# A change to a kernel

A Trainium2 kernel in raw Bass. Each change is traced through the code before it is run; then its result is given, and at the end why.

## The inputs

From the reference program:

~~~python
D_MODEL = 1024
BATCH = 1
SEQ = 256
DEPTH = 2
GRID_W = 64
CTX_LEN = 256
ATTN_HEADS = 4
ATTN_HEAD_DIM = 64
ATTN_V_DIM = 2 * ATTN_HEAD_DIM
ATTN_WIDTH = ATTN_HEADS * ATTN_V_DIM
CONV_WIDTH = D_MODEL // 4
CONV_K = 3
POOL_WIDTH = D_MODEL // 4
POOL_WINDOWS = (2, 4, 8, 16)
POOL_GROUPS = len(POOL_WINDOWS)
POOL_GROUP_DIM = POOL_WIDTH // POOL_GROUPS
MIX_WIDTH = ATTN_WIDTH + CONV_WIDTH + POOL_WIDTH
D_FF = 2816
ROPE_BASE = 10000.0
Q_BLOCK = 128
N_MOD = 9
EPS = 1e-6
COL_SIZES = (ATTN_WIDTH, ATTN_WIDTH, ATTN_WIDTH, CONV_WIDTH, CONV_WIDTH, CONV_WIDTH, POOL_WIDTH)
COL_SPLITS = tuple(int(v) for v in np.cumsum(COL_SIZES)[:-1])
IN_COLS = sum(COL_SIZES)
kernel_name = "hymba_diffattn_conv_pool_macaron_dit"
_drawn_inputs = setup_inputs
def setup_inputs(seed: int = 0) -> dict:
    key = jax.random.key(seed)
    ks = jax.random.split(key, 20)
    def n(k, shape, s):
        return jax.random.normal(k, shape, jnp.float32) * s
    return {
        "x": n(ks[0], (BATCH, SEQ, D_MODEL), 1.0),
        "c": n(ks[1], (BATCH, D_MODEL), 1.0),
        "ctx": n(ks[2], (BATCH, CTX_LEN, D_MODEL), 1.0),
        "c_ctx": n(ks[3], (D_MODEL,), 1.0),
        "norm_w": 1.0 + n(ks[4], (DEPTH, 3, D_MODEL), 0.1),
        "w_mod": n(ks[5], (DEPTH, D_MODEL, N_MOD * D_MODEL), 0.5 * D_MODEL ** -0.5),
        "b_mod": n(ks[6], (DEPTH, N_MOD * D_MODEL), 0.02),
        "ffn1_w_gu": n(ks[7], (DEPTH, D_MODEL, 2 * D_FF), D_MODEL ** -0.5),
        "ffn1_w_down": n(ks[8], (DEPTH, D_FF, D_MODEL), D_FF ** -0.5),
        "ffn2_w_gu": n(ks[9], (DEPTH, D_MODEL, 2 * D_FF), D_MODEL ** -0.5),
        "ffn2_w_down": n(ks[10], (DEPTH, D_FF, D_MODEL), D_FF ** -0.5),
        "w_in": n(ks[11], (DEPTH, D_MODEL, IN_COLS), D_MODEL ** -0.5),
        "w_out": n(ks[12], (DEPTH, MIX_WIDTH, D_MODEL), MIX_WIDTH ** -0.5),
        "q_norm_w": 1.0 + n(ks[13], (DEPTH, ATTN_HEAD_DIM), 0.1),
        "k_norm_w": 1.0 + n(ks[14], (DEPTH, ATTN_HEAD_DIM), 0.1),
        "lambda_qk": n(ks[15], (DEPTH, 4, ATTN_HEAD_DIM), 0.1),
        "subln_w": 1.0 + n(ks[16], (DEPTH, ATTN_V_DIM), 0.1),
        "conv_w": n(ks[17], (DEPTH, CONV_K, CONV_WIDTH), CONV_K ** -0.5),
        "pool_w": n(ks[18], (DEPTH, POOL_GROUPS, POOL_GROUP_DIM, POOL_GROUP_DIM), POOL_GROUP_DIM ** -0.5),
        "pool_scale": 1.0 + n(ks[19], (DEPTH, POOL_WIDTH), 0.1),
    }
def setup_inputs(seed=0):
    import zlib
    import numpy as np
    out = dict(_drawn_inputs(seed))
    spreads = {}
    factors = {'q_norm_w': 5.227, 'k_norm_w': 5.438, 'lambda_qk': 8.0, 'pool_scale': 3.214}
    for name, (base, spread) in spreads.items():
        noise = np.random.default_rng([zlib.crc32(name.encode()), seed]).standard_normal(out[name].shape)
        drawn = base * np.exp(spread * noise) if base else spread * noise
        out[name] = __import__('jax').numpy.asarray(drawn.astype(out[name].dtype))
    for name, factor in factors.items():
        out[name] = (out[name] * factor).astype(out[name].dtype)
    return out
~~~

## The kernel

This version passes the check below. Parts that the changes do not touch are left out, as marked.

~~~python
import math
from contextlib import ExitStack
import numpy as np
import concourse.bass as bass
from concourse import mybir
from concourse.alu_op_type import AluOpType as ALU
F32, F32R = mybir.dt.float32, mybir.dt.float32r
ACT = mybir.ActivationFunctionType
AX = mybir.AxisListType
P = 128
D = 1024
DC = D // P
S = 256
T = 2 * S
DEPTH = 2
F_FF = 2816
FC = F_FF // P
H = 4
DH = 64
# ... lines 20 to 25 left out
TILES = 8
BLK = TILES * P
RING = 5
SPL = 4
GU = 2 * FC
DN = FC
HALF = DN // 2
# ... lines 33 to 35 left out
OQ = CQ + CB
# ... lines 37 to 39 left out
FFN = GU + DN
MIX = VB + QKB + CB + OB
PER_LAYER = 2 * FFN + MIX
# ... lines 43 to 48 stand in the diff
STATS_BEHIND = ({3: (1,), 4: (2,), 5: (), 6: (5,), 7: (6,)}, {3: (1,), 4: (2,), 5: (), 6: (4,), 7: (6,)})
NORM_FROM, WIDE_FROM = 3, 18
START_UNITS = 4
X_PARTS = 4
WARM = 9
# ... lines 54 to 63 stand in the diff
STAT_BANK = (4, 3, 4, 3, 3, 4)
OUT_BANKS = ((4, 5, 6, 7), (0, 1, 2, 3))
TAIL = 4
# ... lines 67 to 80 left out
def program(nc, wstream, wmod, cols, x_t, out):
    with ExitStack() as ctx:
        def sb(name, shape, dt=F32):
            return ctx.enter_context(nc.sbuf_tensor(name, shape, dt))
        def sem(name):
            return ctx.enter_context(nc.semaphore(name))
        cb = sb("cb", [P, 2, D])
        ring = ExitStack()
        raw = ring.enter_context(nc.sbuf_tensor("raw", [P, RING, BLK], F32))
        ring.close()
        wlo = sb("wlo", [P, RING, TILES, P], F32R)
        whi = sb("whi", [P, SPL, TILES, P], F32R)
        h = sb("h", [P, DC, T])
        xh = sb("xh", [P, DC, T], F32R)
        xl = sb("xl", [P, DC, T], F32R)
        xh32 = xh[:, :, :].bitcast(F32)
# ... lines 97 to 110 left out
        products = shared_a[:, 0:D]
        sq = shared_a[:, 0:2 * T].rearrange("p (a t) -> p a t", a=2)
        ssq = shared_a[:, 2 * T:3 * T]
        shared_b = sb("shared_b", [P, 4 * T])
        sil = shared_b[:, 0:2 * T].rearrange("p (a t) -> p a t", a=2)
        af = shared_b[:, 2 * T:4 * T].rearrange("p (a t) -> p a t", a=2)
        lnv = shared_b[:, 0:T]
        rstd = shared_b[:, T:2 * T]
        xt = shared_b[:, 2 * T:4 * T].rearrange("p (a t) -> p a t", a=4)
# ... lines 120 to 131 stand in the diff
        lamk = wm0_place.enter_context(nc.sbuf_tensor("lamk", [P, NLAM], F32))
        lamt = wm0_place.enter_context(nc.sbuf_tensor("lamt", [P, 2, DH], F32))
        wm0_place.close()
        heads_low = ExitStack()
        kql = heads_low.enter_context(nc.sbuf_tensor("kql", [P, 8, T], F32R))
        heads_low.close()
        kq = sb("kq", [P, 8, T])
        vt = sb("vt", [P, 4, T])
        fifth = ExitStack()
        fifth.enter_context(nc.sbuf_tensor("five", [P, 5, T], F32))
# ... lines 142 to 159 left out
        of = sb("of", [P, 4, H, P])
# ... lines 161 to 171 left out
        ps = ctx.enter_context(nc.psum_tensor("ps", [P, 8, T], F32))
# ... lines 173 to 178 left out
        raw_in = [sem(f"raw_in{i}") for i in range(RING)]
        hi_done = sem("hi_done")
        lo_done = sem("lo_done")
        block_done = sem("block_done")
# ... lines 183 to 206 left out
        silu_done = sem("silu_done")
        mul_done = sem("mul_done")
        ah_done = sem("ah_done")
        al_done = sem("al_done")
# ... lines 211 to 256 left out
        ha_lo = sem("ha_lo")
        gu_scaled = sem("gu_scaled")
        srow_done = sem("srow_done")
# ... lines 260 to 265 stand in the diff
            return T if m < 5 else S
        def normed(d):
            return cx[:, 4 + d // 2, d % 2 * S:d % 2 * S + S]
# ... lines 269 to 316 left out
        def value_copied(t):
            return (6, 5, 4, 7).index(4 + t)
        def idle_bank(p):
# ... lines 320 to 325 stand in the diff
        lam_init = [0.8 - 0.6 * math.exp(-0.3 * l) for l in range(DEPTH)]
        block = ctx.enter_context(nc.Block())
        @block.sync
        def _(sp):
# ... lines 330 to 333 left out
            def load(n):
                sp.dma_start(raw[:, n % RING, :], wstream[n]).then_inc(raw_in[n % RING], 16)
# ... lines 336 to 352 left out
            for n in range(RING, NB):
                sp.wait_ge(block_done, n - RING + 1)
# ... lines 355 to 360 left out
        def _(pool):
            u0 = START_UNITS * PAIRS
            pool.wait_ge(wm0_in[DC - 1], 16)
            for c in range(2):
                pool.dma_start(wm[:, c, :, :].rearrange("p a n -> p (a n)"), wmod[u0 + c]).then_inc(wm_in[c], 16)
            def loads(a, b):
                with pool.Fori(a, b) as i:
                    for c in range(2):
                        pool.wait_ge(wm_used, i * 2 + (c - 1 - u0))
# ... lines 370 to 380 left out
            def conv_pool_low(l):
                w = ntile(l)
                for k, c in enumerate(TAIL_CHUNKS[:4]):
# ... lines 384 to 386 left out
                    pool.tensor_tensor(xl[:, c, 0:w], cx[:, c, 0:w], xh32[:, c, 0:w], ALU.subtract)\
                        .then_inc(cl_done, 1)
            after_mix = (LATE_UNIT + 1) * PAIRS // 2 + 1
            loads(u0 // 2 + 1, after_mix)
            zeros(0)
            conv_pool_low(0)
            loads(after_mix, UNITS * PAIRS // 2)
            zeros(1)
# ... lines 395 to 400 stand in the diff
                    act.wait_ge(block_done, n - SPL + 1)
                act.activation(whi[:, n % SPL, :, :].rearrange("p a b -> p (a b)"), raw[:, n % RING, :], ACT.Copy)\
                    .then_inc(hi_done, 1)
            def split_next(n):
                if n + SPL < NB:
                    split(n + SPL)
            def silu(f, j, n0, w):
                act.wait_ge(block_done, n0 + 2 * j + 2)
# ... lines 409 to 438 stand in the diff
                if f == 0:
                    act.wait_ge(lam_red, 1)
                    act.activation(lamc[:, :, 2:4], lamc[:, :, 0:2], ACT.Exp).then_inc(lam_exp, 1)
                nd = n0 + GU + HALF
                for b in range(HALF - TAIL):
                    split_next(nd + b)
                boundary(m + 1, nd + HALF)
            def high_last(d):
                act.wait_ge(h_done, h_count(4, d, 0))
                act.activation(xh_last[:, d, 0:S], h[:, d, 0:S], ACT.Identity, scale=acol[:, 5, d, 0:1]).then_inc(ha_hi, 1)
            def ffn_last():
                f, w = 3, S
                F0 = FC * f
                n0 = PER_LAYER + FFN + MIX
# ... lines 453 to 459 stand in the diff
                            .then_inc(xn_hi, 1)
                    b = 2 * j % 4
                    act.wait_ge(block_done, n0 + 2 * j + 2)
                    if j >= 2:
                        act.wait_ge(mul_done, F0 + j - 1)
                    if 2 * j < WIDE_FROM:
                        act.activation(srow[:, j % 2, :, 0:1], ps[:, b:b + 2, S:S + 1], ACT.Copy)\
                            .then_inc(srow_done, 1)
                    else:
                        act.activation(low_products(j), ps[:, b:b + 2, S:T], ACT.Copy).then_inc(srow_done, 1)
                    split_next(n0 + 2 * j + 1)
                    act.wait_ge(gu_scaled, j + 1)
                    act.wait_ge(mul_done, F0 + j - 1)
                    if 2 * j < WIDE_FROM:
                        act.wait_ge(srow_done, j + 1)
                        act.activation(sil[:, j % 2, 0:w], gu_last[:, 0, :], ACT.Silu, bias=srow[:, j % 2, 0, 0:1])\
# ... lines 476 to 482 stand in the diff
                act.preload_act_table_set("natural_log_exp_and_others")
            def square(m, d, s=None):
# ... lines 485 to 502 left out
            def high(m, s, d):
# ... lines 504 to 525 left out
            def mixer(l):
# ... lines 527 to 541 left out
                def head_high(b):
                    act.wait_ge(qk_ready, 8 * l + b + 1)
                    act.activation(kq_high(b)[:, 0:wid(b)], kq[:, b, 0:wid(b)], ACT.Copy).then_inc(kq_hi, 1)
                for b in range(QKB):
                    split_next(n0 + b)
                    act.wait_ge(block_done, n0 + b + 1)
                    act.activation(kq[:, b, 0:wid(b)], ps[:, b % 4, 0:wid(b)], ACT.Copy).then_inc(evac, 1)
# ... lines 549 to 580 left out
                def conv_out(j):
                    act.wait_ge(block_done, n0 + CQ + j + 1)
                    act.activation(cx[:, C_SLOTS[j], 0:w], ps[:, 6 + j % 2, 0:w], ACT.Copy).then_inc(evac, 1)
# ... lines 584 to 671 left out
                else:
                    act.wait_ge(mod_col, UNITS)
                    act.activation(xh_last[:, :, S:XW], modc[:, N_MOD + 6, :, :], ACT.Copy).then_inc(shift_hi, 1)
# ... lines 675 to 684 left out
            act.activation(cs[:, :], col("c", 0, DC * 2), ACT.Silu).then_inc(cs_done, 1)
# ... lines 686 to 727 left out
        def _(dve):
# ... lines 729 to 733 left out
            def split(n):
                dve.wait_ge(hi_done, n + 1)
                dve.tensor_tensor(wlo[:, n % RING, :, :].rearrange("p a b -> p (a b)"), raw[:, n % RING, :],
                                  whi[:, n % SPL, :, :].rearrange("p a b -> p (a b)").bitcast(F32), ALU.subtract)\
                    .then_inc(lo_done, 1)
            def split_next(n):
                if n + SPL < NB:
                    split(n + SPL)
            def mod_pair(u, p):
                n = unit_steps(u) + 2 * p
                if n == 0:
                    dve.wait_ge(cb_done, 1)
                dve.wait_ge(wm_in[p % 2], 16 * (((u - START_UNITS) * PAIRS + p) // 2 + 1))
                flat = modc[:, :, :, :].rearrange("p a b c -> p (a b c)")
                for v in range(2):
                    at = u * UC + 2 * p + v
                    rows = wm[:, p % 2, :, :].rearrange("p a n -> p (a n)")
                    dve.scalar_tensor_tensor(rows if v else products, rows, 1.0, cb[:, v, :], ALU.mult, ALU.mult,
# ... lines 752 to 770 stand in the diff
                own(dve.tensor_scalar(gcol[:, m, :, :], modc[:, N_MOD * l + 3 * st + 2, :, :],
                                      1.0 if st == 1 else 0.5, None, ALU.mult))
            def update(m, d, bank, s=None):
                for v in range(streams(m + 1)) if s is None else (s,):
                    ins = dve.scalar_tensor_tensor(h[:, d, v * S:(v + 1) * S], ps[:, bank, v * S:(v + 1) * S],
                                                   gcol[:, m, d, v:v + 1], h[:, d, v * S:(v + 1) * S],
                                                   ALU.mult, ALU.add)
                ins.then_inc(h_done, 1)
            def update_wide(m, d, bank):
                own(dve.scalar_tensor_tensor(h[:, d, 0:S], ps[:, bank, S:2 * S], gcol[:, m, d, 0:1], h[:, d, 0:S],
                                             ALU.mult, ALU.add))
                dve.scalar_tensor_tensor(h[:, d, 0:S], ps[:, bank, 0:S], gcol[:, m, d, 0:1], h[:, d, 0:S],
                                         ALU.mult, ALU.add).then_inc(h_done, 1)
            def add_square(m, d, s=None):
# ... lines 785 to 787 left out
                if d == 0:
                    if m > 0:
                        dve.wait_ge(stat_done, ST0[m])
                    dve.tensor_copy(ssq[:, a:b], sq[:, 0, a:b]).then_inc(ssq_done, 1)
                else:
                    dve.wait_ge(ssq_done, add_count(m, d, q) - 1)
                    dve.tensor_tensor(ssq[:, a:b], ssq[:, a:b], sq[:, d % 2, a:b], ALU.add).then_inc(ssq_done, 1)
# ... lines 795 to 801 left out
            def scaled(m, s, d):
# ... lines 803 to 807 left out
                dve.scalar_tensor_tensor(xt[:, (g - 1) % 4, :], h[:, d, s * S:(s + 1) * S],
                                         acol[:, m, d, s:s + 1], rstd[:, s * S:(s + 1) * S],
                                         ALU.mult, ALU.mult).then_inc(xt_done, 1)
            def low(m, s, d):
# ... lines 812 to 825 left out
            def part(m, d, s, n):
# ... lines 827 to 831 left out
                elif m == 1:
                    dve.wait_ge(block_done, n - TAIL + k + 1)
                else:
                    dve.wait_ge(block_done, n)
            def boundary(m, n, banks):
# ... lines 837 to 853 left out
                for d in range(JOINT, DC):
                    part(m - 1, d, 1, n)
                    update(m - 1, d, banks[1][d % 4], 1)
# ... lines 857 to 859 left out
                split(n + 3)
                norm_stream(m, 1)
            def ffn(l, st):
                f = 2 * l + (st == 2)
# ... lines 864 to 894 stand in the diff
                dve.wait_ge(block_done, nd + HALF)
                for d in range(JOINT):
                    update(m, d, DN_BANKS[0][d])
                    if d:
                        add_square(m + 1, d - 1)
                add_square(m + 1, JOINT - 1)
# ... lines 901 to 909 stand in the diff
                boundary(m + 1, nd + HALF, DN_BANKS)
            def low_last(d):
                dve.wait_ge(ha_hi, d + 1)
                dve.scalar_tensor_tensor(xl_last[:, d, 0:S], h[:, d, 0:S], acol[:, 5, d, 0:1],
                                         xh_last[:, d, 0:S].bitcast(F32), ALU.mult, ALU.subtract).then_inc(ha_lo, 1)
            def ffn_last():
                f, m, w = 3, 5, S
                F0 = FC * f
                n0 = PER_LAYER + FFN + MIX
                rows = rstd_last.rearrange("p (o t) -> p o t", o=1).broadcast_to([P, 2, S])
                gate_columns(m)
# ... lines 921 to 927 stand in the diff
                    for d in normed_at(j):
                        dve.scalar_tensor_tensor(normed(d), h[:, d, 0:S], acol[:, m, d, 0:1], rstd_last,
                                                 ALU.mult, ALU.mult).then_inc(xn_done, 1)
                    dve.wait_ge(srow_done, j + 1)
                    if 2 * j < WIDE_FROM:
                        dve.tensor_tensor(gu_last, ps[:, b:b + 2, 0:S], rows, ALU.mult).then_inc(gu_scaled, 1)
                    else:
                        dve.tensor_tensor(gu_last, ps[:, b:b + 2, 0:S], low_products(j), ALU.add).then_inc(gu_scaled, 1)
                    split_next(n0 + 2 * j + 1)
                    for d in normed_at(j):
                        dve.wait_ge(xn_hi, d + 1)
                        dve.scalar_tensor_tensor(xh[:, d, S:T], normed(d), modc[:, N_MOD + 6, d, 0:1],
                                                 xh[:, d, 0:S].bitcast(F32), ALU.add, ALU.subtract).then_inc(xn_lo, 1)
                    dve.wait_ge(gu_scaled, j + 1)
                    dve.wait_ge(silu_done, F0 + j + 1)
                    if 2 * j < WIDE_FROM:
                        dve.scalar_tensor_tensor(af[:, j % 2, 0:w], gu_last[:, 1, :], srow[:, j % 2, 1, 0:1],
                                                 sil[:, j % 2, 0:w], ALU.add, ALU.mult).then_inc(mul_done, 1)
# ... lines 946 to 952 stand in the diff
                dve.wait_ge(block_done, nd + HALF)
                for d in range(JOINT):
                    update_wide(m, d, DN_BANKS[1][d])
                nd += HALF
                for b in range(HALF - TAIL):
                    split_next(nd + b)
                for d in range(JOINT, DC):
                    if d < DC - 1:
                        dve.wait_ge(part_done, PART0[m] + d - JOINT + 1)
                    else:
                        dve.wait_ge(block_done, nd + HALF)
# ... lines 964 to 978 left out
            def conv_gate(l, c):
                w = ntile(l)
                dve.wait_ge(evac, EV[l] + CQ + 7 + c)
                dve.tensor_tensor(cx[:, 4 + c, 0:w], cx[:, c, 0:w], cx[:, 4 + c, 0:w], ALU.mult).then_inc(y_done, 1)
# ... lines 983 to 988 left out
            def pool_window(l, c, k):
                ns = ntile(l) // S
                src, dst = (pad0, pad1) if k % 2 == 0 else (pad1, pad0)
# ... lines 992 to 1000 left out
            def pool_end(l, c):
                ns = ntile(l) // S
                u = cx[:, 6 + c, 0:ns * S].rearrange("p (s t) -> p s t", t=S)
                dve.tensor_tensor(u, cy[:, 0:ns, :], u, ALU.subtract).then_inc(pooled_done, 1)
# ... lines 1005 to 1012 left out
            def rope(l, b):
# ... lines 1014 to 1016 left out
                dve.scalar_tensor_tensor(kq[:, b, 0:wb], kq[:, b, 0:wb], col("kw", l) if b < 4 else qws[:, l:l + 1],
                                         rq[:, b % 2, 0:wb], ALU.mult, ALU.mult).then_inc(qk_used, 1)
# ... lines 1019 to 1022 left out
                dve.tensor_tensor(kq[:, b, 0:S], kq[:, b, 0:S], rot[:, :], ALU.add).then_inc(qk_ready, 1)
            def head_low(l, b):
                wb = T if b < 4 else ntile(l)
                dve.wait_ge(kq_hi, 8 * l + b + 1)
                dve.tensor_tensor(kql[:, b, 0:wb], kq[:, b, 0:wb], kq_high(b)[:, 0:wb].bitcast(F32),
                                  ALU.subtract).then_inc(kq_lo, 1)
# ... lines 1029 to 1236 left out
        def _(pe):
            def three(out_ap, hi_w, lo_w, hi_x, lo_x, start, stop):
                pe.matmul(out_ap, hi_w, hi_x, start=start, stop=False)
                pe.matmul(out_ap, hi_w, lo_x, start=False, stop=False)
                return pe.matmul(out_ap, lo_w, hi_x, start=False, stop=stop)
            def column_block(n, bank, a, b, last=True, middle=(DC, None, None)):
                pe.wait_ge(lo_done, n + 1)
                for c in range(DC):
                    if c == middle[0]:
                        middle[2](middle[1])
                    ins = three(ps[:, bank, a:b], whi[:, n % SPL, c, :], wlo[:, n % RING, c, :],
                                xh[:, c, a:b], xl[:, c, a:b], c == 0, c == DC - 1)
                if last:
                    ins.then_inc(block_done, 1)
                return ins
            def first_blocks(m, n):
                for s in range(streams(m)):
                    a, b = s * S, (s + 1) * S
                    last = s == streams(m) - 1
# ... lines 1256 to 1273 left out
            def ffn_last():
# ... lines 1275 to 1293 left out
                for b in range(FIRST, GU):
                    if b % 2 == 0:
                        pe.wait_ge(gu_scaled, b // 2 - 1)
                    pe.wait_ge(lo_done, n0 + b + 1)
# ... lines 1298 to 1301 left out
                    ins.then_inc(block_done, 1)
                def down(hf, b, order, parts=0):
                    n = n0 + GU + HALF * hf + b
                    banks = DN_BANKS[1 - hf]
                    pe.wait_ge(lo_done, n + 1)
                    for r, d in order:
                        pair = hidden_last[:, 2 * b + r, :, :]
                        hi_w, lo_w = whi[:, n % SPL, 4 * r + d, :], wlo[:, n % RING, 4 * r + d, :]
# ... lines 1310 to 1318 left out
                    ins.then_inc(block_done, 1)
# ... lines 1320 to 1322 left out
                for b in range(HALF):
                    pe.wait_ge(al_done, FC * f + 2 * b + 2)
                    down(0, b, by_row)
                pe.wait_ge(gu_scaled, FC)
# ... lines 1327 to 1348 left out
            def start_chunk(q, d):
                n = q
                if d == 0:
                    pe.wait_ge(lo_done, n + 1)
# ... lines 1353 to 1355 left out
                if d == DC - 1:
                    ins.then_inc(block_done, 1)
            def opening():
# ... lines 1359 to 1396 left out
                start_turn(7)
                start_chunk(1, 4)
                start_chunk(2, 4)
# ... lines 1400 to 1405 stand in the diff
                pe.wait_ge(ssq_done, add_count(m, DC - 1, q))
                pe.matmul(ps[:, STAT_BANK[m], a:b], col("ones", 0, P), ssq[:, a:b], start=True, stop=True)\
                    .then_inc(stat_done, 1)
            def ffn(l, st):
# ... lines 1410 to 1413 left out
                F0 = FC * f
                if m == 0:
# ... lines 1416 to 1426 stand in the diff
                    for r, d in order:
                        if hf == 0 and b == 0 and r == 0:
                            pe.wait_ge(mul_done, F0 + FC - (d < 2))
                        src = (2 * b + r) * T
                        ins = three(ps[:, banks[d], a:z], whi[:, n % SPL, 4 * r + d, :],
                                    wlo[:, n % RING, 4 * r + d, :], ah[:, src + a:src + z], al[:, src + a:src + z],
# ... lines 1433 to 1439 left out
                for b in range(HALF):
                    pe.wait_ge(al_done, F0 + 2 * b + 2)
                    down(0, b, pairs if b == 0 else by_row, DN_BANKS[0]).then_inc(block_done, 1)
                main = HALF - TAIL
                for b in range(main):
                    down(1, b, by_row, DN_BANKS[1], final=main - 1).then_inc(block_done, 1)
# ... lines 1446 to 1450 left out
                for b in range(main, HALF - 1):
                    down(1, b, by_row, DN_BANKS[1], S, T, first=main).then_inc(block_done, 1)
                    if b == main:
                        norm_stat(m + 1, 0)
                down(1, HALF - 1, by_bank, DN_BANKS[1], S, T, first=main, parts=3).then_inc(block_done, 1)
            def mixer(l):
# ... lines 1457 to 1485 left out
                def value_block(b):
                    n = n0 + VQ + b
                    pe.wait_ge(lo_done, n + 1)
# ... lines 1489 to 1495 left out
                    ins.then_inc(block_done, 1)
                us = units(l)
                def scores(k):
# ... lines 1499 to 1506 left out
                    if l == 1:
                        pe.wait_ge(qk_ready, 8 * l + H + hds[-1] + 1)
                        for b in range(2):
                            rows = slice(DH * b, DH * b + DH)
# ... lines 1511 to 1515 left out
                    for j, hd in enumerate(hds):
                        q_hi, k_hi = kq_high(H + hd), kq_high(hd)
                        q_lo, k_lo = kql[:, H + hd, :], kql[:, hd, :]
                        for i, (q, k_) in enumerate(((q_hi, k_hi), (q_hi, k_lo), (q_lo, k_hi))):
                            for b in range(2):
                                rows = slice(DH * b, DH * b + DH)
# ... lines 1522 to 1568 left out
                def half_block(p):
                    j, half = divmod(p, 2)
# ... lines 1571 to 1644 left out
                for s in range(2):
                    for d in range(JOINT, OB):
                        if s == 1:
                            pe.wait_ge(h_done, h_count(m, d - 4, 0))
                        half = column_block(n0 + OQ + d, OUT_BANKS[s][d % 4], s * S, (s + 1) * S, last=False)
# ... lines 1650 to 1664 left out
def kernel(x, c, ctx, c_ctx, norm_w, w_mod, b_mod, ffn1_w_gu, ffn1_w_down, ffn2_w_gu, ffn2_w_down,
# ... lines 1666 to 1670 left out
    for l in range(DEPTH):
# ... lines 1672 to 1677 left out
        q, k, v, cb, cc, cxx, pu = (wi[:, a:b] for a, b in
# ... lines 1679 to 1689 left out
    early = f(w_mod)[0][:, 0:EARLY_MODS * D].reshape(2, DC // 2, P, EARLY_MODS, DC, P).transpose(4, 0, 2, 1, 3, 5)
# ... lines 1691 to 1738 left out
~~~

## The check

Each version is built for the chip and then run in the instruction-level simulator with its race detector on. The run must end, and the outputs must be finite and agree with the reference within bounds. A version can fail by a data race, a semaphore race, a deadlock, NaN or inf, wrong values, a read of memory that it has not written, or a refusal by the build. The simulator fills memory that was never written with NaN and refuses most reads of bytes that still belong to an earlier tile.

## Change 1, to the kernel above

~~~diff
--- before.py
+++ after.py
@@ -43,6 +43,7 @@
 NB = DEPTH * PER_LAYER
 HN = D // 2
 PAIRS = DC // 2
+KQ = DC // 2
 UNITS = DEPTH * N_MOD * 2
 UC = HN // P * 2
 STATS_WITHIN = ({3: (4, 0), 5: (4, 3), 6: (4, 4)}, {3: (4, 0), 6: (1, 3), 7: (4, 5)})
@@ -54,10 +55,16 @@
 SPARE_BANK = 2
 EARLY_MODS = 2
 ROWS_BANKS, TURN_BANKS = (5, 7), (6, 3)
-UNIT_AT = {0: (4, GU // 4), 1: (16, GU // 4), 2: (27, 9)}
+UNIT_AT = {0: (4, 12), 1: (16, 11), 2: (27, 9)}
 LATE_UNIT = 15
-LAG = 4
-SET_ENDS = {0: 16, 1: 27, 2: 36}
+SEVENS = ((7, 11, 15, 19), (5, 7, 9, 11, 13, 15, 17, 19), (5, 7, 9, 11, 13, 15, 17, 19))
+MODS_GU = ({2: 1, 3: 1, 4: 2, 5: 2, 7: 2, 8: 2, 9: 2, 11: 2, 12: 2, 13: 2, 15: 2, 16: 2, 17: 2, 19: 2, 20: 2, 21: 1},
+           {1: 1, 2: 1, 3: 1, 5: 2, 7: 2, 9: 2, 11: 2, 13: 2, 15: 2, 17: 2, 19: 2, 20: 2, 21: 1},
+           {1: 1, 2: 1, 3: 1, 5: 2, 7: 2, 9: 2, 11: 2, 13: 2, 15: 2, 17: 2, 19: 2, 20: 2, 21: 1})
+MODS_DN = ({b: 1 for b in range(18)} | {12: 2}, {b: 1 for b in range(18)} | {12: 2, 13: 2, 14: 2, 15: 2},
+           {b: 1 for b in range(14)})
+HALVES_AT = {20: (0, 1), 21: (2, 3, 4)}
+HALVES_DN = 5
 DN_BANKS = ((0, 1, 2, 3), (4, 6, 7, 5))
 FIRST = 3
 FIRST_BANKS = ((0, 1, 2), (0, 1, 2), (5, 6, 7), (0, 1, 2), (0, 1, 2), (0, 1, 2))
@@ -120,12 +127,30 @@
         rstd_last = shared_b[:, T + S:2 * T]
         gu_last = af[:, :, S:T]
         hidden = ExitStack()
+        al = hidden.enter_context(nc.sbuf_tensor("al", [P, FC * T], F32R))
         ah = hidden.enter_context(nc.sbuf_tensor("ah", [P, FC * T], F32R))
-        al = hidden.enter_context(nc.sbuf_tensor("al", [P, FC * T], F32R))
         hidden.close()
-        xh_last = ah[:, 0:DC * T].rearrange("p (c t) -> p c t", c=DC)
-        xl_last = ah[:, DC * T:2 * DC * T].rearrange("p (c t) -> p c t", c=DC)
-        hidden_last = al[:, 0:2 * FC * S].rearrange("p (j v t) -> p j v t", j=FC, v=2)
+        xh_last = al[:, 0:DC * T].rearrange("p (c t) -> p c t", c=DC)
+        xl_last = al[:, DC * T:2 * DC * T].rearrange("p (c t) -> p c t", c=DC)
+        hidden_last = ah[:, 0:2 * FC * S].rearrange("p (j v t) -> p j v t", j=FC, v=2)
+        rounded = ExitStack()
+        hid = rounded.enter_context(nc.sbuf_tensor("hid", [P, FC * T], F32))
+        tlo = rounded.enter_context(nc.sbuf_tensor("tlo", [P, 4, KQ, 2, P], F32R))
+        slo = rounded.enter_context(nc.sbuf_tensor("slo", [P, 3, KQ, P], F32R))
+        thi = rounded.enter_context(nc.sbuf_tensor("thi", [P, 4, KQ, 2, P], F32R))
+        shi = rounded.enter_context(nc.sbuf_tensor("shi", [P, 3, KQ, P], F32R))
+        rounded.close()
+        sums = ExitStack()
+        sums.enter_context(nc.sbuf_tensor("sums_behind", [P, FC * T], F32))
+        t32 = sums.enter_context(nc.sbuf_tensor("t32", [P, 4, KQ, 2, P], F32))
+        s32 = sums.enter_context(nc.sbuf_tensor("s32", [P, 3, KQ * P], F32))
+        sums.close()
+        x32 = hid[:, 11 * T:19 * T].rearrange("p (c s h t) -> p c s h t", c=DC, s=2, h=2)
+        xh_half = xh[:, :, :].rearrange("p c (s h t) -> p c s h t", s=2, h=2)
+        xl_half = xl[:, :, :].rearrange("p c (s h t) -> p c s h t", s=2, h=2)
+        first_up = shared_b[:, 2 * T:3 * T]
+        two_ups = shared_b[:, 3 * T:4 * T]
+        ups = ssq
         wm0_place = ExitStack()
         wm0 = wm0_place.enter_context(nc.sbuf_tensor("wm0", [P, DC, 2, 2 * HN], F32))
         wm0_rows = wm0_place.enter_context(nc.sbuf_tensor("wm0_rows", [P, 2, EARLY_MODS * P], F32))
@@ -260,6 +285,23 @@
         xn_done = sem("xn_done")
         xn_hi = sem("xn_hi")
         xn_lo = sem("xn_lo")
+        x_sum = sem("x_sum")
+        tsum_done = sem("tsum_done")
+        thi_done = sem("thi_done")
+        tlo_done = sem("tlo_done")
+        wsum_done = sem("wsum_done")
+        shi_done = sem("shi_done")
+        slo_done = sem("slo_done")
+        product1 = sem("product1")
+        products26 = sem("products26")
+        products75 = sem("products75")
+        products43 = sem("products43")
+        s1_done = sem("s1_done")
+        gate_a = sem("gate_a")
+        silu_a = sem("silu_a")
+        two_done = sem("two_done")
+        ups_done = sem("ups_done")
+        gate_b = sem("gate_b")
         def kq_high(b):
             return kh[:, b, :] if b < 4 else qh[:, b - 4, :] if b < 7 else qh_last[:, :]
         def width(m):
@@ -320,6 +362,12 @@
             return 6 + (p // 2 + 1) % 2
         def gu_bank(f, b):
             return FIRST_BANKS[3 * (f // 2) + 2 * (f % 2)][b] if b < FIRST else b % 4
+        def seven(f, j):
+            return f < 3 and j in SEVENS[f]
+        def seventh(f, j):
+            return sum(len(SEVENS[i]) for i in range(f)) + SEVENS[f].index(j)
+        def sevens_until(f):
+            return sum(len(SEVENS[i]) for i in range(f + 1))
         def unit_steps(u):
             return 2 * PAIRS * (u - START_UNITS)
         B_win = [PER_LAYER * l + FFN for l in range(DEPTH)]
@@ -395,6 +443,7 @@
             conv_pool_low(1)
         @block.scalar
         def _(act):
+            x_sums = [0]
             def split(n):
                 act.wait_ge(raw_in[n % RING], 16 * (n // RING + 1))
                 if n >= SPL:
@@ -409,30 +458,68 @@
                 if FC * f + j >= 2:
                     act.wait_ge(mul_done, FC * f + j - 1)
                 act.activation(sil[:, j % 2, 0:w], ps[:, gu_bank(f, 2 * j), 0:w], ACT.Silu).then_inc(silu_done, 1)
-            def hidden_high(f, j, w):
+            def hidden_high(f, j):
                 act.wait_ge(mul_done, FC * f + j + 1)
-                high = ah[:, j * T:j * T + w] if f < 3 else hidden_last[:, j, 0, :]
-                act.activation(high, af[:, j % 2, 0:w], ACT.Copy).then_inc(ah_done, 1)
+                if f < 3:
+                    act.wait_ge(products43, sevens_until(f))
+                    act.activation(ah[:, j * T:(j + 1) * T], hid[:, j * T:(j + 1) * T], ACT.Copy).then_inc(ah_done, 1)
+                    return
+                act.activation(hidden_last[:, j, 0, :], af[:, j % 2, 0:S], ACT.Copy).then_inc(ah_done, 1)
+            def x_sums_high():
+                for k in range(4):
+                    act.wait_ge(tsum_done, 4 * x_sums[0] + k + 1)
+                    act.activation(thi[:, k, :, :, :], t32[:, k, :, :, :], ACT.Copy).then_inc(thi_done, 1)
+                x_sums[0] += 1
+            def weight_sums_high(f, j, n):
+                k = seventh(f, j)
+                split(n)
+                act.wait_ge(wsum_done, 4 * k + 2)
+                split(n + 1)
+                act.wait_ge(wsum_done, 4 * k + 4)
+                act.activation(shi[:, :, :, :].rearrange("p k c n -> p (k c n)"),
+                               s32[:, :, :].rearrange("p k n -> p (k n)"), ACT.Copy).then_inc(shi_done, 1)
+            def silu_seven(f, j):
+                k = seventh(f, j)
+                act.wait_ge(product1, k + 1)
+                act.wait_ge(mul_done, FC * f + j - 1)
+                act.activation(ups[:, 0:S], ps[:, 7, 0:S], ACT.Copy).then_inc(s1_done, 1)
+                act.wait_ge(gate_a, k + 1)
+                act.activation(sil[:, j % 2, 0:S], first_up[:, 0:S], ACT.Silu).then_inc(silu_a, 1)
+                act.wait_ge(gate_b, k + 1)
+                act.activation(sil[:, j % 2, S:T], first_up[:, S:T], ACT.Silu).then_inc(silu_done, 1)
             def ffn(l, st):
                 f = 2 * l + (st == 2)
                 n0 = PER_LAYER * l + (0 if st == 0 else FFN + MIX)
                 m = 3 * l + st
                 w = width(m)
                 for j in range(FC):
-                    split_next(n0 + 2 * j)
-                    if j:
-                        hidden_high(f, j - 1, w)
+                    n = n0 + 2 * j
+                    if not seven(f, j + 2) and not seven(f, j + 1):
+                        split_next(n)
                     if f == 0 and j == 1:
                         act.wait_ge(cb_in, 16)
                         act.activation(cb[:, :, :], cb[:, :, :], ACT.Silu).then_inc(cb_done, 1)
                         act.wait_ge(cols2_in, 16)
                         act.activation(halves_r[:, :], col("halves", 0, P), ACT.Copy).then_inc(halves_in, 1)
                         act.activation(ones_r[:, :], col("ones", 0, P), ACT.Copy).then_inc(ones_in, 1)
-                    silu(f, j, n0, w)
-                    split_next(n0 + 2 * j + 1)
-                hidden_high(f, FC - 1, w)
+                    if seven(f, j + 1):
+                        weight_sums_high(f, j + 1, n + 2)
+                    if j == 3:
+                        x_sums_high()
+                    for c in HALVES_AT.get(j, ()):
+                        hidden_high(f, c)
+                    if seven(f, j):
+                        silu_seven(f, j)
+                    else:
+                        silu(f, j, n0, w)
+                    if seven(f, j + 1):
+                        split_next(n)
+                    if not seven(f, j + 2):
+                        split_next(n + 1)
                 for b in range(HALF):
                     split_next(n0 + GU + b)
+                    for c in range(HALVES_DN + 2 * b, min(HALVES_DN + 2 * b + 2, FC)):
+                        hidden_high(f, c)
                 for d in range(JOINT):
                     square(m + 1, d)
                 ln_exp_tables()
@@ -453,7 +540,7 @@
                 for j in range(FC):
                     split_next(n0 + 2 * j)
                     if j:
-                        hidden_high(f, j - 1, w)
+                        hidden_high(f, j - 1)
                     for d in normed_at(j):
                         act.wait_ge(xn_done, d + 1)
                         act.activation(xh[:, d, 0:S], normed(d), ACT.Identity, bias=modc[:, N_MOD + 6, d, 0:1])\
@@ -476,7 +563,7 @@
                             .then_inc(silu_done, 1)
                     else:
                         act.activation(sil[:, j % 2, 0:w], gu_last[:, 0, :], ACT.Silu).then_inc(silu_done, 1)
-                hidden_high(f, FC - 1, w)
+                hidden_high(f, FC - 1)
                 for b in range(DN - TAIL):
                     split_next(n0 + GU + b)
             def ln_exp_tables():
@@ -752,19 +839,95 @@
                                              accum_out=flat[:, at:at + 1]).then_inc(mod_acc, 1)
                 dve.wait_ge(mod_acc, n + 2)
                 dve.sem_inc(wm_used, 1)
-            def mod_columns(f):
-                u0, n = UNIT_AT[f][0], SET_ENDS[f] - UNIT_AT[f][0]
+            def mod_columns(u0, n):
                 flat = modc[:, :, :, :].rearrange("p a b c -> p (a b c)")[:, u0 * UC:(u0 + n) * UC]
                 dve.tensor_tensor(flat, flat, col("b_mod", u0 * UC, n * UC), ALU.add).then_inc(mod_col, n)
             def hidden(f, j, w):
                 dve.wait_ge(silu_done, FC * f + j + 1)
-                dve.tensor_tensor(af[:, j % 2, 0:w], sil[:, j % 2, 0:w], ps[:, gu_bank(f, 2 * j + 1), 0:w], ALU.mult)\
-                    .then_inc(mul_done, 1)
-            def hidden_low(f, j, w):
+                dve.tensor_tensor(hid[:, j * T:j * T + w], sil[:, j % 2, 0:w], ps[:, gu_bank(f, 2 * j + 1), 0:w],
+                                  ALU.mult).then_inc(mul_done, 1)
+            def hidden_low(f, j):
                 dve.wait_ge(ah_done, FC * f + j + 1)
-                dst = slice(j * T, j * T + w)
-                high, low = (ah[:, dst], al[:, dst]) if f < 3 else (hidden_last[:, j, 0, :], hidden_last[:, j, 1, :])
-                dve.tensor_tensor(low, af[:, j % 2, 0:w], high.bitcast(F32), ALU.subtract).then_inc(al_done, 1)
+                if f < 3:
+                    dst = slice(j * T, (j + 1) * T)
+                    dve.tensor_tensor(al[:, dst], hid[:, dst], ah[:, dst].bitcast(F32), ALU.subtract).then_inc(al_done, 1)
+                    return
+                dve.tensor_tensor(hidden_last[:, j, 1, :], af[:, j % 2, 0:S], hidden_last[:, j, 0, :].bitcast(F32),
+                                  ALU.subtract).then_inc(al_done, 1)
+            def x_whole():
+                for c in range(0, DC, 2):
+                    dve.tensor_tensor(x32[:, c:c + 2, :, :, :].rearrange("p c s h t -> p (c s h t)"),
+                                      xh32[:, c:c + 2, :].rearrange("p c t -> p (c t)"),
+                                      xl[:, c:c + 2, :].bitcast(F32).rearrange("p c t -> p (c t)"), ALU.add)\
+                        .then_inc(x_sum, 1)
+            def x_sums(g):
+                b11, b12 = x32[:, 0:KQ, :, 0, :], x32[:, 0:KQ, :, 1, :]
+                b21, b22 = x32[:, KQ:DC, :, 0, :], x32[:, KQ:DC, :, 1, :]
+                dve.wait_ge(x_sum, 4 * g + 4)
+                dve.tensor_tensor(t32[:, 0, :, :, :], b11, b12, ALU.subtract).then_inc(tsum_done, 1)
+                dve.tensor_tensor(t32[:, 1, :, :, :], b22, b12, ALU.subtract).then_inc(tsum_done, 1)
+                dve.wait_ge(tsum_done, 4 * g + 1)
+                dve.scalar_tensor_tensor(t32[:, 2, :, :, :], t32[:, 0, :, :, :], -1.0, b22, ALU.mult, ALU.subtract)\
+                    .then_inc(tsum_done, 1)
+                dve.wait_ge(tsum_done, 4 * g + 3)
+                dve.scalar_tensor_tensor(t32[:, 3, :, :, :], t32[:, 2, :, :, :], -1.0, b21, ALU.mult, ALU.subtract)\
+                    .then_inc(tsum_done, 1)
+            def x_sums_low(g):
+                for k in range(4):
+                    dve.wait_ge(thi_done, 4 * g + k + 1)
+                    dve.tensor_tensor(tlo[:, k, :, :, :], t32[:, k, :, :, :], thi[:, k, :, :, :].bitcast(F32),
+                                      ALU.subtract).then_inc(tlo_done, 1)
+            def weight_sums(f, j, n):
+                k = seventh(f, j)
+                gate, up = raw[:, n % RING, :], raw[:, (n + 1) % RING, :]
+                dve.wait_ge(raw_in[n % RING], 16 * (n // RING + 1))
+                dve.wait_ge(raw_in[(n + 1) % RING], 16 * ((n + 1) // RING + 1))
+                if k:
+                    dve.wait_ge(products43, k)
+                h = KQ * P
+                dve.tensor_tensor(s32[:, 0, :], up[:, 0:h], up[:, h:2 * h], ALU.add).then_inc(wsum_done, 1)
+                dve.tensor_tensor(up[:, 0:h], up[:, 0:h], gate[:, 0:h], ALU.add).then_inc(wsum_done, 1)
+                dve.wait_ge(wsum_done, 4 * k + 1)
+                dve.tensor_tensor(s32[:, 1, :], s32[:, 0, :], gate[:, 0:h], ALU.add).then_inc(wsum_done, 1)
+                dve.wait_ge(wsum_done, 4 * k + 3)
+                dve.tensor_tensor(s32[:, 2, :], s32[:, 1, :], gate[:, h:2 * h], ALU.add).then_inc(wsum_done, 1)
+            def weight_sums_low(f, j):
+                dve.wait_ge(shi_done, seventh(f, j) + 1)
+                dve.tensor_tensor(slo[:, :, :, :].rearrange("p k c n -> p (k c n)"),
+                                  s32[:, :, :].rearrange("p k n -> p (k n)"),
+                                  shi[:, :, :, :].rearrange("p k c n -> p (k c n)").bitcast(F32), ALU.subtract)\
+                    .then_inc(slo_done, 1)
+            banks = ps[:, :, :].rearrange("p b t -> p (b t)")
+            def twice(a):
+                return a.rearrange("p (o t) -> p o t", o=1).broadcast_to([P, 2, S])
+            def pair_of(a):
+                return a.rearrange("p (o t) -> p o t", o=2)
+            def seven_begin(f, j):
+                k = seventh(f, j)
+                dve.wait_ge(s1_done, k + 1)
+                dve.wait_ge(products26, k + 1)
+                dve.tensor_tensor(pair_of(first_up), twice(ups[:, 0:S]), pair_of(ps[:, 4, :]), ALU.add)\
+                    .then_inc(gate_a, 1)
+                dve.wait_ge(gate_a, k + 1)
+                dve.wait_ge(products75, k + 1)
+                dve.tensor_tensor(pair_of(two_ups), twice(first_up[:, S:T]), pair_of(ps[:, 6, :]), ALU.add)\
+                    .then_inc(two_done, 1)
+            def seven_end(f, j):
+                k = seventh(f, j)
+                dve.wait_ge(two_done, k + 1)
+                dve.wait_ge(products43, k + 1)
+                last = banks[:, 5 * T:8 * T].rearrange("p (a t) -> p a t", a=2)[:, :, 0:S]
+                dve.tensor_tensor(first_up[:, S:T], two_ups[:, S:T], ps[:, 5, S:T], ALU.add).then_inc(gate_b, 1)
+                dve.tensor_tensor(pair_of(ups), twice(two_ups[:, 0:S]), last, ALU.add).then_inc(ups_done, 1)
+            def seven_mul(f, j):
+                k = seventh(f, j)
+                dve.wait_ge(ups_done, k + 1)
+                dve.wait_ge(silu_a, k + 1)
+                dve.wait_ge(silu_done, FC * f + j + 1)
+                out = hid[:, j * T:(j + 1) * T].rearrange("p (s h t) -> p h s t", s=2, h=2)
+                dve.scalar_tensor_tensor(out, ups.rearrange("p (h s t) -> p h s t", s=2, h=2), -1.0,
+                                         sil[:, j % 2, :].rearrange("p (h s t) -> p h s t", s=2, h=2),
+                                         ALU.mult, ALU.mult).then_inc(mul_done, 1)
             def gate_columns(m):
                 l, st = divmod(m, 3)
                 dve.wait_ge(mod_col, 2 * (N_MOD * l + 3 * st + 3))
@@ -864,31 +1027,55 @@
                 m = 3 * l + st
                 n0 = PER_LAYER * l + (0 if st == 0 else FFN + MIX)
                 w = width(m)
-                u0, nu = UNIT_AT.get(f, (0, 0))
-                if f == 0:
-                    nu += 1
-                def mods(b):
-                    i, e = divmod(b - LAG, PAIRS)
-                    if 0 <= i < nu:
-                        mod_pair(u0 + i, e)
+                u0, nu = UNIT_AT[f]
+                made = [0]
+                def mods(count):
+                    for _ in range(count):
+                        mod_pair(u0 + made[0] // PAIRS, made[0] % PAIRS)
+                        made[0] += 1
                 for j in range(FC):
-                    split_next(n0 + 2 * j)
-                    if j:
-                        hidden_low(f, j - 1, w)
-                    mods(2 * j)
+                    n = n0 + 2 * j
+                    if not seven(f, j + 2) and not seven(f, j + 1):
+                        split_next(n)
+                    if seven(f, j + 1):
+                        if not seven(f, j - 1):
+                            weight_sums(f, j + 1, n + 2)
+                        split(n + 2)
+                        split(n + 3)
+                        weight_sums_low(f, j + 1)
+                    if j == 1:
+                        x_whole()
+                    if j == 2:
+                        x_sums(f)
+                    if j == 3:
+                        x_sums_low(f)
+                    for c in HALVES_AT.get(j, ()):
+                        hidden_low(f, c)
+                    mods(MODS_GU[f].get(j, 0))
                     if f == 0 and j == 1:
                         dve.wait_ge(lam_in, 16)
                         lambda_sums()
-                    hidden(f, j, w)
-                    split_next(n0 + 2 * j + 1)
-                    mods(2 * j + 1)
-                hidden_low(f, FC - 1, w)
+                    if seven(f, j):
+                        seven_begin(f, j)
+                        seven_end(f, j)
+                        if seven(f, j + 2):
+                            weight_sums(f, j + 2, n + 4)
+                        seven_mul(f, j)
+                    else:
+                        hidden(f, j, w)
+                    if seven(f, j + 1):
+                        split_next(n)
+                    if not seven(f, j + 2):
+                        split_next(n + 1)
                 nd = n0 + GU
-                for b in range(HALF - 1):
-                    split_next(nd + b)
-                    mods(GU + b)
-                if nu:
-                    mod_columns(f)
+                for b in range(HALF):
+                    if b < HALF - 1:
+                        split_next(nd + b)
+                    for c in range(HALVES_DN + 2 * b, min(HALVES_DN + 2 * b + 2, FC)):
+                        hidden_low(f, c)
+                    mods(MODS_DN[f].get(b, 0))
+                early = made[0] // PAIRS
+                mod_columns(u0, early)
                 gate_columns(m)
                 scale_columns(m + 1)
                 split_next(nd + HALF - 1)
@@ -901,9 +1088,13 @@
                 nd += HALF
                 for b in range(HALF - TAIL):
                     split_next(nd + b)
+                    mods(MODS_DN[f].get(HALF + b, 0))
                     if f == 0 and b == 2:
                         dve.wait_ge(cols2_in, 16)
                         lambda_ends()
+                assert made[0] == nu * PAIRS
+                if early < nu:
+                    mod_columns(u0 + early, nu - early)
                 dve.wait_ge(block_done, nd + HALF - TAIL)
                 for d in range(JOINT, DC):
                     update(m, d, DN_BANKS[1][d % 4])
@@ -921,7 +1112,7 @@
                 for j in range(FC):
                     split_next(n0 + 2 * j)
                     if j:
-                        hidden_low(f, j - 1, w)
+                        hidden_low(f, j - 1)
                     b = 2 * j % 4
                     if j == 0:
                         dve.wait_ge(rstd_done, 2 * m + 1)
@@ -946,7 +1137,7 @@
                     else:
                         dve.tensor_tensor(af[:, j % 2, 0:w], gu_last[:, 1, :], sil[:, j % 2, 0:w], ALU.mult)\
                             .then_inc(mul_done, 1)
-                hidden_low(f, FC - 1, w)
+                hidden_low(f, FC - 1)
                 nd = n0 + GU
                 for b in range(HALF):
                     split_next(nd + b)
@@ -1400,6 +1591,35 @@
                 for d in range(5, DC):
                     for q in range(FIRST):
                         start_chunk(q, d)
+            def seven_products(f, j, n):
+                k = seventh(f, j)
+                gate, up = (n % SPL, n % RING), ((n + 1) % SPL, (n + 1) % RING)
+                def product(bank, at, weight, moving):
+                    out = ps[:, bank, at:at + S].rearrange("p (s t) -> p s t", s=2)
+                    for q in range(KQ):
+                        hi_w, lo_w = weight(q)
+                        hi_x, lo_x = moving(q)
+                        ins = three(out, hi_w, lo_w, hi_x, lo_x, q == 0, q == KQ - 1)
+                    return ins
+                def in_block(slots, c):
+                    return lambda q: (whi[:, slots[0], c + q, :], wlo[:, slots[1], c + q, :])
+                def of_sums(i):
+                    return lambda q: (shi[:, i, q, :], slo[:, i, q, :])
+                def half(c, h):
+                    return lambda q: (xh_half[:, c + q, :, h, :], xl_half[:, c + q, :, h, :])
+                def of_x(i):
+                    return lambda q: (thi[:, i, q, :, :], tlo[:, i, q, :, :])
+                pe.wait_ge(lo_done, n + 1)
+                product(7, 0, in_block(gate, 0), half(0, 0)).then_inc(product1, 1)
+                product(4, 0, in_block(gate, KQ), half(KQ, 0)).then_inc(block_done, 1)
+                pe.wait_ge(lo_done, n + 2)
+                pe.wait_ge(tlo_done, 4 * f + 4)
+                product(5, 0, in_block(up, KQ), of_x(3))
+                product(6, 0, in_block(up, 0), of_x(1)).then_inc(block_done, 1)
+                pe.wait_ge(slo_done, k + 1)
+                product(4, S, of_sums(1), of_x(2)).then_inc(products26, 1)
+                product(6, S, of_sums(0), of_x(0)).then_inc(products75, 1)
+                product(5, S, of_sums(2), half(KQ, 1)).then_inc(products43, 1)
             def norm_stat(m, s=None):
                 a, b = (0, width(m)) if s is None else (s * S, s * S + S)
                 q = s or 0
@@ -1416,11 +1636,14 @@
                     opening()
                 else:
                     first_blocks(m, n0)
-                for i in range(GU // 4):
-                    for e in range(FIRST if i == 0 else 0, 4):
-                        if e % 2 == 0 and i:
-                            pe.wait_ge(mul_done, F0 + 2 * i + e // 2 - 1)
-                        column_block(n0 + 4 * i + e, e, 0, w)
+                column_block(n0 + FIRST, FIRST, 0, w)
+                for j in range(2, FC):
+                    pe.wait_ge(mul_done, F0 + j - 1)
+                    if seven(f, j):
+                        seven_products(f, j, n0 + 2 * j)
+                        continue
+                    for e in range(2):
+                        column_block(n0 + 2 * j + e, (2 * j + e) % 4, 0, w)
                 def down(hf, b, order, banks, a=0, z=w, first=0, final=HALF - 1, parts=0):
                     n = n0 + GU + HALF * hf + b
                     pe.wait_ge(lo_done, n + 1)
~~~

### Trace

1. Hunks in order.
 - Constants: `KQ`=4, `UNIT_AT`, `SEVENS`, `MODS_GU`, `MODS_DN`, `HALVES_*`. `LAG` and `SET_ENDS` go.
 - Buffers: `al` and `ah` swap places. `hid`, `tlo`, `slo`, `thi`, `shi` and `t32`, `s32` alias them; `x32`, `first_up`, `two_ups`, `ups` are views.
 - Seventeen semaphores and the `seven` helpers.
 - ScalarE: `hidden_high`, `x_sums_high`, `weight_sums_high`, `silu_seven`, split order.
 - VectorE: `hid` output, x and weight sums, `seven_*`, mods schedule.
 - PE: `seven_products` on banks 4-7, new gate/up loop.

2. Is the algebra right? Put A11=gate_lo, A12=gate_hi, A2=-up, and B the x quarters.
 - Weights: `s32[0]`=up_lo+up_hi=-S1. `up[:, 0:h]` becomes up_lo+gate_lo=S3. `s32[1]`=-S2. `s32[2]`=gate_hi-S2=S4.
 - x: t0=B11-B12=-T1, t1=B22-B12=T3, t2=-t0-B22=-T2, t3=-t2-B21=T4.
 - Banks: 7 holds P1. 4 holds P2 and P6. 5 holds -P4 (up_hi·T4) and P3. 6 holds P7 and P5.
 - `first_up`=[P1+P2, P1+P6] and `two_ups`=[P1+P6+P7, P1+P6+P5]. `gate_b` adds P3, giving C12.
 - `last` starts at 5T with step 768: bank 5 at 0, then 5·512+768=3328, bank 6 at 256. So `ups`=[P1+P6+P7-P4, P1+P6+P7+P5].
 - That is minus the up result, and `seven_mul` multiplies by -1.0. The values agree. `ups` is (h s t), and the output view "p h s t" of (s h t) restores token order.

3. Do the aliases fit? In elements from the base: `al` 0-11264, `ah` 11264-22528. `hid` 0-11264, `tlo` 11264-15360, `slo` to 16896, `thi` to 20992, `shi` to 22528. `t32` lies exactly on `tlo` and `s32` on `slo`, so those subtractions are exactly in place. No growth. `xh_last`, `xl_last` and `hidden_last` keep their former addresses.

4. Does early use of f=0 hit `wm0`, `lamk` or `lamt`? `wm0` spans 0-16384, the rows reach 16896, and `lamk` starts at 16896, under `thi`. `hid[0]` is written only after `silu_done`, behind the first blocks, whose x needed units 0-3. `thi` is written after `tsum_done`, incremented by VectorE at j=2, after `lambda_sums()` at j=1. `x32` is 5632-9728 at j=1, clear of `lamk`. The reads inside `lambda_sums` are not printed.

5. `x32` is 11T-19T of `hid`, last read at j=2. `hid` block 11 is written at j=11, after VectorE waited `thi_done` at j=3, which ScalarE raises behind `tsum_done`. `x_whole` at j=1 follows `hidden` j=0, so PE has already consumed the complete `xh` and `xl`.

6. Are splits still in order? f=0: j=5 skips both (7 is seven). j=6 does n+2, n+3, then n+4, n+5. j=7 does n+4, n+5. j=9 skips. f=1: j=5 skips, j=6 does 7's pair then 8's, j=19 splits 21's pair. ScalarE and VectorE agree, so `hi_done` and `lo_done` stay dense.

7. Could the raw ring race? VectorE changes `up` after `raw_in`. ScalarE's split(n+1) waits `wsum_done` 4k+2, past the in-place add. The gate is only read before VectorE's own split writes `wlo` over it; `weight_sums(f, j + 2, n + 4)` comes before the next turn's `split(n + 2)`. Load n+5 takes block n's slot after `block_done` n+1, raised after P2, the gate's last use. `s32` overlays `slo`, and `dve.wait_ge(products43, k)` waits out its PE readers. `shi` is behind `wsum_done` 4k+4, hence the same wait.

8. Deadlock at f=1, j=4, 5, 6 with n=n0+8 at j=4? ScalarE split(n+3) needs `block_done` n, i.e. j=3's up, already split. VectorE sums need loads gated by `block_done` n-1. PE j=5 needs `mul_done` F0+4, `lo_done`, `tlo_done` 4f+4=8 (j=3) and `slo_done` (j=4). ScalarE then copies P1, VectorE raises `gate_a`, and PE reaches `products43` needing nothing from either. VectorE `weight_sums` for 7 needs load n0+15, gated by `block_done` n0+11, given after P2. `seven_mul` waits `silu_done`, which waits `gate_b`, raised earlier. The chain runs forward.

9. PSUM collisions? VectorE reads bank 4 after `products26` while PE writes 6; reads 6 after `products75` while PE writes 5; reads 5 and 6 after `products43`, when PE moves on to banks 0,1. ScalarE reads 7 while PE is at 4-6. The next seven waits `mul_done` F0+j-1, covering j-2. The PSUM page of the Trainium skill says a first matmul clears bits over the whole bank: the two halves of a bank are finished groups in turn, so nothing partial is lost. f=1 bank 7 held block 2, whose mul is covered by F0+4. One PSUM input per VectorE instruction holds throughout.

10. Scratch reuse. `ups` is `ssq`; the stat matmul read it before `product1`. The ScalarE copy waits `mul_done`, covering the previous `seven_mul` read. The next seven rewrites `first_up` only after VectorE waited `silu_done`. `products` (0-1024 of `shared_a`) equals `sq`, and mods now run in the second down half. There `add_square(m + 1, JOINT - 1)` has already read `sq` on the same engine, and ScalarE's further squares would need `h` updates issued after those mods; the body of `square` is left out.

11. Hidden halves: `ah` overlays `tlo` to `shi`; ScalarE waits `products43` at `sevens_until(f)` = 4, 12, 20, all sevens of that f. j=20 makes 0,1; j=21 makes 2,3,4; down b makes 5+2b and 6+2b, ending with 21 at b=8. PE needs 2b+2 at b, and 2b+5 exist after b-1. ScalarE's split at b waits only for down b. No cycle.

12. Mods: f=0 29+19=48=12·4. f=1 22+22=44=11·4. f=2 22+14=36=9·4. The assertion holds. Early counts are 40/4=10, 33//4=8 and 33//4=8, leaving 2, 3, 1. `mod_col` reaches 14, 24, 35 before the waits: the printed gate waits are 6, 18, 24, and the scale units needed would be about 10, 22, 28. Totals end at 36. The first mod at j=2 follows `cb_done` from ScalarE j=1.

13. Names: whether left-out lines still use `LAG` or `SET_ENDS`, or define `KQ`, cannot be seen. Local `h` in `weight_sums` shadows only there. The semaphore total cannot be formed; 17 more are added.

14. Every printed suspicion closes. The riskiest access is the `s32` write over `slo`, closed by `dve.wait_ge(products43, k)`; next is `ah` over the sums, closed by `act.wait_ge(products43, sevens_until(f))`. Rounding grows only slightly, since every combination is again split into high and low. The forecast is a pass, with residual risk in the left-out lines.

Verdict before the run: it passes the check (chance of passing: 85 in 100).

### Result

The version was refused by the build.

~~~text
AssertionError: scalar_tensor_tensor: out lowers to [[11264, 128], [128, 2], [256, 2], [1, 128]], which has 3 free dimensions of more than one element; the compiler back end takes at most two besides the partition dimension (contiguous dimensions merge: slice or rearrange the operand so that they do, or issue one scalar_tensor_tensor per outer index) (the compiler back end: "ScalarTensorTensor instruction requires 2D or 3D inputs")
  line 814, in program: @block.vector
  line 1422, in _: ffn(l, 0)
  line 1063, in ffn: seven_mul(f, j)
  line 928, in seven_mul: dve.scalar_tensor_tensor(out, ups.rearrange("p (h s t) -> p h s t", s=2, h=2), -1.0,
~~~

## Trying a fix

The message refuses the output of `seven_mul`: 11264 is `hid`'s partition pitch; the free dimensions are h (step 128, count 2), s (step 256, count 2) and t (step 1, count 128). They cannot merge: h would need step 512 over s, and s step 128 over t. The change's rearrangement `"p (s h t) -> p h s t"` leaves three free dimensions, while `scalar_tensor_tensor` takes two. Reordering to s, h, t would merge `out` but leave `ups` and `sil` three-dimensional. A repair must keep token order with two free dimensions per operand: one instruction for each h, with one `mul_done` increment on the last, as `update` does. The printed x sums need no cure: `b22` and `b21` merge c and s into step 256, count 8.

~~~diff
--- before.py
+++ after.py
@@ -926,7 +926,10 @@
                 dve.wait_ge(silu_done, FC * f + j + 1)
                 out = hid[:, j * T:(j + 1) * T].rearrange("p (s h t) -> p h s t", s=2, h=2)
-                dve.scalar_tensor_tensor(out, ups.rearrange("p (h s t) -> p h s t", s=2, h=2), -1.0,
-                                         sil[:, j % 2, :].rearrange("p (h s t) -> p h s t", s=2, h=2),
-                                         ALU.mult, ALU.mult).then_inc(mul_done, 1)
+                up = ups.rearrange("p (h s t) -> p h s t", s=2, h=2)
+                gate = sil[:, j % 2, :].rearrange("p (h s t) -> p h s t", s=2, h=2)
+                for i in range(2):
+                    ins = dve.scalar_tensor_tensor(out[:, i, :, :], up[:, i, :, :], -1.0, gate[:, i, :, :],
+                                                   ALU.mult, ALU.mult)
+                ins.then_inc(mul_done, 1)
             def gate_columns(m):
                 l, st = divmod(m, 3)
~~~

Each output now has s (step 256, count 2) and t (count 128), and each input half is contiguous, so the operand limit is met. The two instructions write disjoint token quarters in queue order, and `mul_done` still rises once per j, on the second. No space or semaphore is added. The remaining risk lies in what the refusal hid: the PE build of `seven_products`, then races, waits and values in the run, partly resting on left-out lines. Chance of passing: 82 in 100.

The patched version failed with a data race.

~~~text
RaceCondition: Single-core race (core 0)
WRITE(wlo) without proper synchronization with prior op READ(raw) which is DVE instruction #114, but this WRITE is only synchronized with DVE instructions through #113.
Prior Instruction I-3664 : DVE TensorTensor wait:S[wsum_done]>=3 out=[dt.float32@s32_set+1024:[[1536, 128], [1, 512]]] in=[dt.float32@s32_set+512:[[1536, 128], [1, 512]], dt.float32@raw_set+4608:[[5120, 128], [1, 512]]] op=AluOpType.add  update:S[wsum_done]++1
Current Instruction I-3666 : DVE TensorTensor wait:S[hi_done]>=15 out=[dt.float32r@wlo_set+4096:[[5120, 128], [1, 1024]]] in=[dt.float32@raw_set+4096:[[5120, 128], [1, 1024]], dt.float32@whi_set+2048:[[4096, 128], [1, 1024]]] op=AluOpType.subtract  update:S[lo_done]++1
~~~

### A second try, on top of the first

The first fault is gone; a hidden one shows. `wlo` overlays `raw`, and block 14 (`hi_done` 15) uses slot 4, elements 4096-5119. I-3664, the third sum, reads the gate half at 4608. I-3666, the gate's `split(n + 2)`, overwrites the slot. I-3664 waited `wsum_done` 3, its own increment makes 4, and ScalarE's splits wait only 4k+2, so nothing covers DVE #114. Trace step 7 relied on program order. The split must wait 4k+4; waiting there covers both call sites of `weight_sums`. The same slip is mended twice: the in-place `up` add follows its reader without a wait, though this run did not flag it; and mods moved into the second down half write `products` over `sq`, likely before the last `add_square` is known finished.

~~~diff
--- before.py
+++ after.py
@@ -887,6 +887,6 @@
                 h = KQ * P
                 dve.tensor_tensor(s32[:, 0, :], up[:, 0:h], up[:, h:2 * h], ALU.add).then_inc(wsum_done, 1)
+                dve.wait_ge(wsum_done, 4 * k + 1)
                 dve.tensor_tensor(up[:, 0:h], up[:, 0:h], gate[:, 0:h], ALU.add).then_inc(wsum_done, 1)
-                dve.wait_ge(wsum_done, 4 * k + 1)
                 dve.tensor_tensor(s32[:, 1, :], s32[:, 0, :], gate[:, 0:h], ALU.add).then_inc(wsum_done, 1)
                 dve.wait_ge(wsum_done, 4 * k + 3)
@@ -1044,4 +1044,5 @@
                         if not seven(f, j - 1):
                             weight_sums(f, j + 1, n + 2)
+                        dve.wait_ge(wsum_done, 4 * seventh(f, j + 1) + 4)
                         split(n + 2)
                         split(n + 3)
@@ -1089,4 +1090,5 @@
                         add_square(m + 1, d - 1)
                 add_square(m + 1, JOINT - 1)
+                dve.wait_ge(ssq_done, add_count(m + 1, JOINT - 1, 0))
                 nd += HALF
                 for b in range(HALF - TAIL):
~~~

Every new wait counts increments that VectorE has already issued, so none can close a cycle provided `add_count(m + 1, JOINT - 1, 0)` is the count after that joint add, as the printed uses suggest. The four sums finish before either slot is overwritten, and `sq` is read before `products` is rewritten. No semaphore or space is added. Remaining risk: another race, or wrong values, later in the run, where left-out lines share the aliased buffers. Chance of passing: 69 in 100.

The patched version passed the check.

The run confirms that two instructions per j and the `wsum_done` wait clear both reports; the patched version was not run on a chip. The patch cures both faults and keeps the change. It also adds two orderings that no report asked for: the in-place `up` add waits for the first sum, and the mods for `add_square`. No run shows that either is needed, and the latter rests on `add_count`, whose definition is left out. "ScalarE's splits wait only 4k+2": the gate's `split(n)` precedes every `wsum_done` wait. "I-3664, the third sum": it is the fourth of the four weight sums, and the third that writes `s32`.

## Why change 1 failed

The rule of the refusal comes from its message: after contiguous dimensions merge, a `scalar_tensor_tensor` operand may have at most two free dimensions of more than one element. Before the change, `hidden` issued a `tensor_tensor` on one contiguous run per j, so no permuted view met this limit.

The rule of the second fault comes from the race report: VectorE's queue order alone does not protect a read through `raw` from a later write through `wlo` over the same bytes. The writer needs a wait that covers the reader's completion. Before the change, in the printed lines, the split itself was VectorE's reader of a raw block, behind ScalarE's copy through `hi_done`. The weight sums added an earlier VectorE reader, and the gate's `hi_done` does not depend on the last sum.

On a chip. The build refuses this version, so no program exists and nothing reaches a chip.

The trace in hindsight. Step 2 is where the refusal was missed. It took the output view "p h s t" of (s h t) only as a matter of token order, and never wrote its steps or counted its dimensions. Step 9 came nearest to operand legality and closed with "One PSUM input per VectorE instruction holds throughout", which says nothing of shape.

Two of the closures leaned on issue order. Step 7 closed the gate with "only read before VectorE's own split writes `wlo` over it", and the second run reported that access. Step 10 let the mods write `products` over `sq` because `add_square` was earlier "on the same engine". The patched version adds a wait there too, so no run shows whether it would have been reported. Step 14's "Every printed suspicion closes" falls with step 7.

To carry over. When a change gives `scalar_tensor_tensor` a rearranged view, write each operand's [step, count] list, merge what is contiguous, and count the free dimensions left; a permuted split such as "(s h t) -> h s t" keeps all three. When it adds a reader of an aliased buffer, find the wait that covers that reader before the next write, on the same engine too.
